# A change to a kernel

A Trainium2 kernel in Tile. Each change is traced through the code before it is run; then its result is given, and at the end why.

## The inputs

From the reference program:

~~~python
D_MODEL = 1024
BATCH = 1
SEQ = 512
DEPTH = 2
N_MIXERS = 2
N_CONV = (DEPTH + 1) // 2
N_ATTN = DEPTH // 2
CONV_WIDTH = 31
N_HEADS = 8
HEAD_DIM = D_MODEL // (2 * N_HEADS)
V_DIM = 2 * HEAD_DIM
Q_BLOCK = 128
NUM_BUCKETS = 32
MAX_EXACT = NUM_BUCKETS // 2
MAX_DISTANCE = 128
D_FF = int(math.ceil(8 * D_MODEL / 3 / 256) * 256)
PLE_DIM = 256
EPS = 1e-6
kernel_name = "hybrid_conformer_diffattn_trunk"
_drawn_inputs = setup_inputs
def setup_inputs(seed: int = 0) -> dict:
    key = jax.random.key(seed)
    ks = iter(jax.random.split(key, 64))
    f32 = jnp.float32
    def nrm(shape, scale):
        return jax.random.normal(next(ks), shape, f32) * scale
    def gain(shape):
        return 1.0 + nrm(shape, 0.05)
    D = D_MODEL
    return {
        "x": nrm((BATCH, SEQ, D), 1.0),
        "p": nrm((DEPTH, BATCH, SEQ, PLE_DIM), 1.0),
        "conv_norm_g": gain((N_CONV, D)),
        "conv_w_pw1": nrm((N_CONV, D, 2 * D), D ** -0.5),
        "conv_b_pw1": nrm((N_CONV, 2 * D), 0.02),
        "conv_dw_w": nrm((N_CONV, CONV_WIDTH, D), CONV_WIDTH ** -0.5),
        "conv_dw_b": nrm((N_CONV, D), 0.02),
        "conv_ln_g": gain((N_CONV, D)),
        "conv_ln_b": nrm((N_CONV, D), 0.02),
        "conv_w_pw2": nrm((N_CONV, D, D), D ** -0.5),
        "conv_b_pw2": nrm((N_CONV, D), 0.02),
        "attn_norm_g": gain((N_ATTN, D)),
        "attn_w_qkv": nrm((N_ATTN, D, 3 * D), D ** -0.5),
        "attn_q_norm_g": gain((N_ATTN, HEAD_DIM)),
        "attn_k_norm_g": gain((N_ATTN, HEAD_DIM)),
        "attn_lambda_q1": nrm((N_ATTN, HEAD_DIM), 0.1),
        "attn_lambda_k1": nrm((N_ATTN, HEAD_DIM), 0.1),
        "attn_lambda_q2": nrm((N_ATTN, HEAD_DIM), 0.1),
        "attn_lambda_k2": nrm((N_ATTN, HEAD_DIM), 0.1),
        "attn_sub_norm_g": gain((N_ATTN, V_DIM)),
        "attn_w_o": nrm((N_ATTN, D, D), D ** -0.5),
        "rel_bias": nrm((NUM_BUCKETS, N_HEADS), 0.5),
        "ffn_norm_g": gain((DEPTH, D)),
        "ffn_w_gate": nrm((DEPTH, D, D_FF), D ** -0.5),
        "ffn_w_up": nrm((DEPTH, D, D_FF), D ** -0.5),
        "ffn_w_down": nrm((DEPTH, D_FF, D), D_FF ** -0.5),
        "ple_norm_g": gain((DEPTH, D)),
        "ple_w_gate": nrm((DEPTH, D, D), D ** -0.5),
        "ple_w_proj": nrm((DEPTH, PLE_DIM, D), PLE_DIM ** -0.5),
    }
def setup_inputs(seed=0):
    import zlib
    import numpy as np
    out = dict(_drawn_inputs(seed))
    spreads = {}
    factors = {'conv_b_pw1': 3.077,
     'conv_ln_b': 3.371,
     'attn_q_norm_g': 3.123,
     'attn_k_norm_g': 3.233,
     'attn_lambda_k1': 2.939,
     'attn_lambda_k2': 4.573,
     'attn_sub_norm_g': 2.749,
     'ple_norm_g': 5.69}
    for name, (base, spread) in spreads.items():
        noise = np.random.default_rng([zlib.crc32(name.encode()), seed]).standard_normal(out[name].shape)
        drawn = base * np.exp(spread * noise) if base else spread * noise
        out[name] = __import__('jax').numpy.asarray(drawn.astype(out[name].dtype))
    for name, factor in factors.items():
        out[name] = (out[name] * factor).astype(out[name].dtype)
    return out
~~~

## The kernel

This version passes the check below.

~~~python
import math
from contextlib import ExitStack
import numpy as np
import concourse.bass as bass
import concourse.tile as tile
from concourse import mybir
from concourse._compat import with_exitstack
from concourse.masks import make_identity
F32 = mybir.dt.float32
F32R = mybir.dt.float32r
AF = mybir.ActivationFunctionType
ALU = mybir.AluOpType
AX = mybir.AxisListType
PSUM = bass.MemoryType.PSUM
DRAM = bass.MemoryType.DRAM
P = 128
S = 512
D = 1024
NC = D // P
NH = 8
DH = 64
KW = 31
DFF = 2816
FC = DFF // P
PARTS = [(0, 8), (8, 8), (16, 6)]
EPS = 1e-6
LAMBDA_INIT = 0.8 - 0.6 * math.exp(-0.3 * 1)
NEG = -1.0e30
RW = 640
VEC = {}
_at = 0
for _n, _c in (
    ("conv_g", 8), ("b_pw1", 16), ("dw_b", 8), ("ln_g", 8), ("ln_b", 8), ("b_pw2", 8),
    ("attn_g", 8), ("ffn_g0", 8), ("ffn_g1", 8), ("ple_g0", 8), ("ple_g1", 8),
    ("sub_g", 1), ("q_g", 1), ("k_g", 1), ("dw_w", 8 * KW),
):
    VEC[_n] = (_at, _c)
    _at += _c
NV = _at
N_PW1, N_PROJ, N_PW2, N_PLE, N_V, N_QK, N_WO = 16, 2, 8, 8, 8, 16, 8
N_FFN = sum(2 * n + NC for _, n in PARTS)
PE_TAPS = (0, 5, 5, 6, 6, 6, 8, 14)
POOL_TAPS = (12, 11, 11, 11, 11, 11, 10, 6)
@with_exitstack
def trunk(ctx, tc, xT, pT, wts, vec, rel, onehot, lamv, out):
    nc = tc.nc
    V, A, G, T = nc.vector, nc.scalar, nc.gpsimd, nc.tensor
    pool = ctx.enter_context(tc.tile_pool(name="sb", bufs=1))
    psum = ctx.enter_context(tc.tile_pool(name="ps", bufs=1, space=PSUM))
    dram = ctx.enter_context(tc.tile_pool(name="dr", bufs=1, space=DRAM))
    uid = [0]
    def sb(shape, tag, bufs, dt=F32):
        uid[0] += 1
        return pool.tile(shape, dt, tag=tag, name=f"{tag}_{uid[0]}", bufs=bufs)
    def ps(tag, bufs, shape=(P, S)):
        uid[0] += 1
        return psum.tile(list(shape), F32, tag=tag, name=f"{tag}_{uid[0]}", bufs=bufs)
    mm = lambda: ps("mm", 4)
    sc = lambda: ps("sc", 2)
    tp = lambda: ps("tp", 2)
    wk = lambda dt=F32, shape=(P, S): sb(list(shape), "wk", 4, dt)
    big = lambda dt=F32, shape=(P, S): sb(list(shape), "big", 5, dt)
    f = lambda ap: ap.bitcast(F32)
    vt = sb([P, NV], "vec", 1)
    NVA = VEC["dw_w"][0]
    nc.scalar.dma_start(vt[:, :NVA], vec[:, :NVA])
    def col(name, i=0):
        a, _ = VEC[name]
        return vt[:, a + i : a + i + 1]
    ident = sb([P, P], "ident", 1)
    make_identity(nc, ident)
    ones = sb([P, P], "ones", 1)
    V.memset(ones, 1.0)
    mhalf = sb([P, 8], "mhalf", 1)
    V.memset(mhalf, -0.5)
    wnext = [0]
    def weight(n=1024, pieces=1, between=()):
        i = wnext[0]
        wnext[0] += 1
        raw = sb([P, 1024], "wraw", 2)
        hi = sb([P, 1024], "whi", 4, F32R)
        lo = sb([P, 1024], "wlo", 4, F32R)
        for k in range(pieces):
            cut = slice(k * n // pieces, (k + 1) * n // pieces)
            nc.sync.dma_start(raw[:, cut], wts[i, :, cut])
            if k < len(between):
                between[k]()
            A.copy(hi[:, cut], raw[:, cut])
            V.tensor_tensor(lo[:, cut], raw[:, cut], f(hi[:, cut]), ALU.subtract)
        return hi, lo
    def mm3(acc, a, b, first, last):
        (ah, al), (bh, bl) = a, b
        T.matmul(acc, al, bh, start=first, stop=False)
        T.matmul(acc, ah, bl, start=False, stop=False)
        T.matmul(acc, ah, bh, start=False, stop=last)
    def wpart(w, k):
        return tuple(t[:, k * P : (k + 1) * P] for t in w)
    def both(t):
        return t[0], t[1]
    h = [sb([P, S], f"h{c}", 1) for c in range(NC)]
    def split_scaled(src, scale, hi, lo):
        A.activation(hi, src, AF.Copy, scale=scale)
        V.scalar_tensor_tensor(lo, src, scale, f(hi), ALU.mult, ALU.subtract)
    class Norm:
        def __init__(self, g, acc_engine=None):
            self.g, self.u, self.acc = g, [], sb([P, S], "acc", 1)
            self.eng = acc_engine or G
        def chunk(self, c):
            hi = sb([P, S], f"A{2 * c}", 1, F32R)
            lo = sb([P, S], f"A{2 * c + 1}", 1, F32R)
            split_scaled(h[c], col(self.g, c), hi, lo)
            self.u.append((hi, lo))
            if c == 0:
                A.activation(self.acc, h[c], AF.Square)
            else:
                sq = wk()
                A.activation(sq, h[c], AF.Square)
                self.eng.tensor_tensor(self.acc, self.acc, sq, ALU.add)
        def columns(self):
            t = tp()
            for b in range(4):
                T.matmul(t[:, b : b + 1], self.acc[:, b * P : (b + 1) * P], ones[:, 0:1], start=True, stop=True)
            return rsqrt_cols(t[:, 0:4], 4, 1.0 / D)
        def rows(self):
            r = sb([P, S], "rb", 1)
            A.copy(r, to_rows(self.columns()))
            return r
    def rsqrt_cols(src, n, inv):
        v = sb([P, 8], "v8", 2)
        V.tensor_scalar(v[:, :n], src, inv, EPS, ALU.mult, ALU.add)
        r = sb([P, 8], "r8", 2)
        G.tensor_tensor(r[:, :n], v[:, :n], mhalf[:, :n], ALU.pow)
        return r[:, :n]
    def to_rows(r):
        dg = wk()
        V.tensor_tensor(
            dg.rearrange("p (b t) -> p b t", b=4),
            ident.unsqueeze(1).to_broadcast([P, 4, P]),
            r.unsqueeze(2).to_broadcast([P, 4, P]),
            ALU.mult,
        )
        t = tp()
        T.matmul(t, ones, dg, start=True, stop=True)
        return t
    norm = Norm("conv_g", V)
    def load(c):
        return lambda: nc.sync.dma_start(h[c], xT[c])
    w0 = weight(pieces=2, between=(load(0),))
    norm.chunk(0)
    w1 = weight(pieces=2, between=(load(1), load(2)))
    pairs = [(w1, w0)]
    for c in range(3, NC):
        load(c)()
    nc.sync.dma_start(vt[:, NVA:], vec[:, NVA:])
    for c in range(1, NC):
        norm.chunk(c)
    NPE = max(PE_TAPS)
    dwh = sb([P, NC, NPE], "dwh", 1, F32R)
    dwl = sb([P, NC, NPE], "dwl", 1, F32R)
    dww = vt[:, VEC["dw_w"][0] : VEC["dw_w"][0] + NC * KW].rearrange("p (c j) -> p c j", c=NC)[:, :, 0:NPE]
    A.copy(dwh, dww)
    V.tensor_tensor(dwl, dww, f(dwh), ALU.subtract)
    def pfeatures(layer):
        raw = sb([P, 1024], "C0", 2)
        nc.scalar.dma_start(raw, pT[layer])
        hi, lo = sb([P, 1024], "C1", 2, F32R), sb([P, 1024], "C2", 2, F32R)
        A.copy(hi, raw)
        V.tensor_tensor(lo, raw, f(hi), ALU.subtract)
        return hi, lo
    def project(ph, m, w, o):
        acc = mm()
        for k in range(2):
            mm3(
                acc,
                wpart(w, 2 * (m % 4) + k),
                tuple(t[:, k * S : (k + 1) * S] for t in ph),
                k == 0,
                k == 1,
            )
        A.copy(o, acc)
        return o
    y = []
    PAD = KW - 1
    ups = {}
    accs = {}
    dgs = [0]
    rb = None
    tmean = None
    def half(w):
        acc = mm()
        for k in range(NC):
            mm3(acc, wpart(w, k), norm.u[k], k == 0, k == NC - 1)
        return acc
    def wt(c, j):
        return col("dw_w", c * KW + j)
    def pe_taps(c):
        up = ups[c]
        acc = accs[c] = sc()
        if not PE_TAPS[c]:
            return
        uh = sb([P, S + PAD], "wth", 2, F32R)
        ul = sb([P, S + PAD], "wtl", 2, F32R)
        A.copy(uh, up)
        V.tensor_tensor(ul, up, f(uh), ALU.subtract)
        for j in range(PE_TAPS[c]):
            if j % 2 == 0:
                dg = sb([P, 4, P], f"D{dgs[0] % 8}", 1, F32R)
                dgs[0] += 1
            dh, dl = dg[:, j % 2 * 2], dg[:, j % 2 * 2 + 1]
            A.activation(dh, ident, AF.Copy, scale=f(dwh[:, c, j : j + 1]))
            A.activation(dl, ident, AF.Copy, scale=f(dwl[:, c, j : j + 1]))
            mm3(
                acc, (dh, dl), (uh[:, j : j + S], ul[:, j : j + S]),
                j == 0, j == PE_TAPS[c] - 1,
            )
    def other_taps(c):
        up, acc = ups[c], accs[c]
        tap = lambda j: up[:, j : j + S]
        a, b = PE_TAPS[c], PE_TAPS[c] + POOL_TAPS[c]
        pacc = wk()
        for j in range(a, b):
            if j == a:
                A.activation(pacc, tap(j), AF.Identity, scale=wt(c, j), bias=col("dw_b", c))
            else:
                pr = big()
                A.activation(pr, tap(j), AF.Copy, scale=wt(c, j))
                G.tensor_tensor(pacc, pacc, pr, ALU.add)
        if not a:
            V.tensor_scalar(acc, tap(b), wt(c, b), None, ALU.mult)
            b += 1
        for j in range(b, KW):
            V.scalar_tensor_tensor(acc, tap(j), wt(c, j), acc, ALU.mult, ALU.add)
        yc = sb([P, S], f"B{c}", 1)
        V.tensor_tensor(yc, acc, pacc, ALU.add)
        y.append(yc)
    def mean(c):
        T.matmul(tmean, ones, y[c], start=(c == 0), stop=(c == NC - 1))
    for c in range(NC):
        wa, wg = pairs[c]
        if c == 0:
            pg, pa = half(wg), half(wa)
            rb = norm.rows()
            tmean = tp()
        if c + 1 < NC:
            pairs.append((weight(), weight())[::-1])
        if c > 0:
            pg = half(wg)
            pe_taps(c - 1)
            pa = half(wa)
        tg, ta = big(), big()
        V.tensor_tensor(tg, pg, rb, ALU.mult)
        A.activation(tg, tg, AF.Sigmoid, bias=col("b_pw1", 8 + c))
        V.tensor_tensor(ta, pa, rb, ALU.mult)
        up = ups[c] = sb([P, S + PAD], f"C{c % 4}", 2)
        G.memset(up[:, :PAD], 0.0)
        V.scalar_tensor_tensor(up[:, PAD:], ta, col("b_pw1", c), tg, ALU.add, ALU.mult)
        if c > 0:
            other_taps(c - 1)
        if c > 1:
            mean(c - 2)
    pe_taps(NC - 1)
    mean(NC - 2)
    other_taps(NC - 1)
    mean(NC - 1)
    tvar = sc()
    for c in range(NC):
        V.scalar_tensor_tensor(y[c], tmean, -1.0 / D, y[c], ALU.mult, ALU.add)
        sq = wk()
        A.activation(sq, y[c], AF.Square)
        T.matmul(tvar, ones, sq, start=(c == 0), stop=(c == NC - 1))
    vs = sb([P, 8], "v8", 2)
    junk = wk()
    for b in range(4):
        V.tensor_tensor_reduce(
            out=junk[:, b * P : (b + 1) * P], in0=tvar[:, b * P : (b + 1) * P], in1=ident,
            scale=1.0, scalar=0.0, op0=ALU.mult, op1=ALU.add, accum_out=vs[:, b : b + 1],
        )
    lrow = to_rows(rsqrt_cols(vs[:, 0:4], 4, 1.0 / D))
    pp = []
    scr1 = dram.tile([NC, P, S], F32, tag="pp1", name="pp1")
    for layer in range(2):
        ph = pfeatures(layer)
        for m in range(NC):
            if m % 4 == 0:
                w = weight()
            if layer == 0:
                pp.append(project(ph, m, w, sb([P, S], f"D{m}", 1)))
            else:
                nc.scalar.dma_start(scr1[m], project(ph, m, w, big()))
    z = []
    for c in range(NC):
        V.tensor_tensor(y[c], y[c], lrow, ALU.mult)
        A.activation(y[c], y[c], AF.Silu, scale=col("ln_g", c), bias=col("ln_b", c))
        hi = sb([P, S], f"A{2 * c}", 1, F32R)
        lo = sb([P, S], f"A{2 * c + 1}", 1, F32R)
        A.copy(hi, y[c])
        V.tensor_tensor(lo, y[c], f(hi), ALU.subtract)
        z.append((hi, lo))
    def linear(n_in, src, consume, group0=1):
        m = 0
        while m < NC:
            g = group0 if m == 0 else 1
            ws = [weight(n_in * P) for _ in range(g)]
            accs = [mm() for _ in range(g)]
            for k in range(n_in):
                for w_, a_ in zip(ws, accs):
                    mm3(a_, wpart(w_, k), src[k], k == 0, k == n_in - 1)
            for i in range(g):
                consume(m + i, accs[i])
            m += g
    norm = Norm("ffn_g0")
    def add_conv(m, acc):
        V.scalar_tensor_tensor(h[m], acc, col("b_pw2", m), h[m], ALU.add, ALU.add)
        norm.chunk(m)
    linear(NC, z, add_conv, 3)
    def ffn(norm, after):
        rb = None
        for at, (f0, n) in enumerate(PARTS):
            hid = []
            for i in range(n):
                wg, wu = weight(), weight()
                pg, pu = mm(), mm()
                for k in range(NC):
                    mm3(pg, wpart(wg, k), norm.u[k], k == 0, k == NC - 1)
                for k in range(NC):
                    mm3(pu, wpart(wu, k), norm.u[k], k == 0, k == NC - 1)
                if rb is None:
                    rb = norm.rows()
                tg, tu = big(), big()
                V.tensor_tensor(tg, pg, rb, ALU.mult)
                A.activation(tg, tg, AF.Silu)
                V.tensor_tensor(tu, pu, rb, ALU.mult)
                V.tensor_tensor(tu, tu, tg, ALU.mult)
                hl = sb([P, 2, S], f"B{i}", 1, F32R)
                A.copy(hl[:, 0], tu)
                V.tensor_tensor(hl[:, 1], tu, f(hl[:, 0]), ALU.subtract)
                hid.append((hl[:, 0], hl[:, 1]))
            def add(m, acc):
                V.tensor_tensor(h[m], acc, h[m], ALU.add)
                if at == len(PARTS) - 1:
                    after.chunk(m)
            linear(n, hid, add, 2)
    def ple(norm, pp, after):
        rb = []
        def gate(m, acc):
            if not rb:
                rb.append(norm.rows())
            t = big()
            V.tensor_tensor(t, acc, rb[0], ALU.mult)
            A.activation(t, t, AF.Sigmoid)
            V.tensor_tensor(t, t, pp[m], ALU.mult)
            V.tensor_tensor(h[m], h[m], t, ALU.add)
            after(m)
        linear(NC, norm.u, gate)
    n2 = Norm("ple_g0")
    ffn(norm, n2)
    norm = Norm("attn_g")
    ple(n2, pp, norm.chunk)
    rl = sb([33, NH], "rl", 1)
    V.memset(rl, 1.0)
    nc.scalar.dma_start(rl[0:32, :], rel)
    oh = sb([33, RW], "C0", 2)
    nc.scalar.dma_start(oh, onehot)
    brow = sb([NH, RW], "C1", 2)
    for k in range(2):
        t = tp()
        T.matmul(t[0:NH, 0 : RW // 2], rl, oh[:, k * (RW // 2) : (k + 1) * (RW // 2)], start=True, stop=True)
        V.tensor_copy(brow[:, k * (RW // 2) : (k + 1) * (RW // 2)], t[0:NH, 0 : RW // 2])
    scr = dram.tile([NH, RW], F32, tag="scr", name="scr")
    nc.scalar.dma_start(scr, brow)
    def bias(hd):
        b = sb([P, S], "bias", 2)
        nc.scalar.dma_start(b, bass.AP(scr.tensor, scr.offset + hd * RW, [[1, P], [1, S]]))
        return b
    lv = wk(F32, (P, 4, DH))
    nc.scalar.dma_start(lv, bass.AP(lamv.tensor, lamv.offset, [[0, P], [DH, 4], [1, DH]]))
    V.tensor_tensor(lv[:, 0:2], lv[:, 0:2], lv[:, 2:4], ALU.mult)
    lam = sb([P, 4], "lam", 1)
    V.tensor_reduce(out=lam[:, 0:2], in_=lv[:, 0:2], op=ALU.add, axis=AX.X)
    A.activation(lam[:, 0:2], lam[:, 0:2], AF.Exp)
    V.tensor_tensor(lam[:, 2:3], lam[:, 1:2], lam[:, 0:1], ALU.subtract)
    V.tensor_scalar(lam[:, 3:4], lam[:, 2:3], -LAMBDA_INIT, None, ALU.add)
    mlam = lam[:, 3:4]
    gains = sb([P, 2], "gains", 1)
    V.tensor_scalar(gains[:, 0:1], col("q_g"), float(DH) ** -0.5, None, ALU.mult)
    V.tensor_scalar(gains[:, 1:2], col("sub_g"), 1.0 - LAMBDA_INIT, None, ALU.mult)
    u = norm.u
    rcol = [None]
    def slab():
        ws = [weight() for _ in range(4)]
        return [
            tuple(t[:, j * S : (j + 1) * S] for t in ws[k])
            for k in range(4)
            for j in range(2)
        ]
    def tokens(ws, tb):
        acc = mm()
        for k in range(NC):
            a = tuple(t[:, tb * P : (tb + 1) * P] for t in u[k])
            mm3(acc, a, ws[k], k == 0, k == NC - 1)
        if rcol[0] is None:
            r = sb([P, 4], "rcol", 1)
            V.tensor_copy(r, norm.columns())
            rcol[0] = r
        return acc, rcol[0][:, tb : tb + 1]
    val = {}
    for s in range(2):
        ws = slab()
        for tb in range(4):
            acc, r = tokens(ws, tb)
            vt_ = sb([P, 4, 2, P], f"B{4 * s + tb}", 1, F32R)
            a3 = acc.rearrange("p (h d) -> p h d", h=4)
            A.activation(vt_[:, :, 0, :], a3, AF.Copy, scale=r)
            V.scalar_tensor_tensor(vt_[:, :, 1, :], a3, r, f(vt_[:, :, 0, :]), ALU.mult, ALU.subtract)
            for i in range(4):
                val[4 * s + i, tb] = vt_[:, i].rearrange("p a d -> p (a d)")
    qk = {}
    def unit(pair, ws, tb):
        if tb == 0:
            qk[pair] = [sb([P, 2, S], f"C{i}", 2, F32R) for i in range(4)]
        acc, r = tokens(ws, tb)
        q = big()
        A.activation(q, acc, AF.Copy, scale=r)
        sq = wk()
        G.tensor_tensor(sq, q, q, ALU.mult)
        ss = sb([P, 8], "v8", 2)
        V.tensor_reduce(out=ss, in_=sq.rearrange("p (g d) -> p g d", g=8), op=ALU.add, axis=AX.X)
        rs = rsqrt_cols(ss, 8, 1.0 / DH)
        q3 = q.rearrange("p (g d) -> p g d", g=8)
        G.tensor_tensor(q3, q3, rs.unsqueeze(2).to_broadcast([P, 8, DH]), ALU.mult)
        return pair, tb, q
    def unit_end(pair, tb, q):
        qh, ql, kh, kl = qk[pair]
        t = tp()
        for i in range(4):
            T.transpose(t[:, i * P : (i + 1) * P], q[:, i * P : (i + 1) * P], ident)
        t4 = t.rearrange("p (h c t) -> p h c t", h=2, c=2)
        for c, g, hi, lo in ((0, gains[:, 0:1], qh, ql), (1, col("k_g"), kh, kl)):
            cut = slice(tb * P, (tb + 1) * P)
            A.activation(hi[:, :, cut], t4[:, :, c], AF.Copy, scale=g)
            V.scalar_tensor_tensor(lo[:, :, cut], t4[:, :, c], g, f(hi[:, :, cut]), ALU.mult, ALU.subtract)
    biases = {}
    state = {}
    def stage_s(hd, qb):
        if qb == 0:
            biases[hd] = bias(hd)
        b = biases[hd]
        n = (qb + 1) * P
        brev = bass.AP(b.tensor, b.offset + (S - 1) - (S - n), [list(b.ap[0]), [-1, n]])
        qh, ql, kh, kl = qk[hd // 2]
        i = hd % 2
        es, st = [], sb([P, 8], "st", 4)
        for c in range(2):
            rows = slice(c * DH, (c + 1) * DH)
            cut = slice(qb * P, (qb + 1) * P)
            acc = sc()
            mm3(
                acc[:, :n],
                (qh[rows, i, cut], ql[rows, i, cut]),
                (kh[rows, i, 0:n], kl[rows, i, 0:n]),
                True, True,
            )
            e = big()
            V.tensor_tensor_reduce(
                out=e[:, :n], in0=acc[:, :n], in1=brev, scale=-1.0, scalar=3.0e38,
                op0=ALU.add, op1=ALU.min, accum_out=st[:, c : c + 1],
            )
            A.activation(e[:, :n], e[:, :n], AF.Exp, scale=-1.0, bias=st[:, c : c + 1], accum_out=st[:, 2 + c : 3 + c])
            es.append(e)
        V.reciprocal(st[:, 4:6], st[:, 2:4])
        V.tensor_tensor(st[:, 6:7], st[:, 5:6], mlam, ALU.mult)
        V.tensor_scalar(es[1][:, :n], es[1][:, :n], st[:, 6:7], None, ALU.mult)
        V.scalar_tensor_tensor(es[0][:, :n], es[0][:, :n], st[:, 4:5], es[1][:, :n], ALU.mult, ALU.add)
        state[hd, qb] = es[0]
    def stage_t(hd, qb):
        w_ = state[hd, qb]
        n = (qb + 1) * P
        t = tp()
        for k in range(qb + 1):
            T.transpose(t[:, k * P : (k + 1) * P], w_[:, k * P : (k + 1) * P], ident)
        hi, lo = sb([P, S], "wth", 2, F32R), sb([P, S], "wtl", 2, F32R)
        A.copy(hi[:, :n], t[:, :n])
        V.tensor_tensor(lo[:, :n], t[:, :n], f(hi[:, :n]), ALU.subtract)
        state[hd, qb] = hi, lo
    oacc = {}
    osb = {}
    def stage_a(hd, qb):
        if qb % 2 == 0:
            oacc[hd, qb // 2] = mm()
        o = oacc[hd, qb // 2][:, (qb % 2) * 2 * P : (qb % 2 + 1) * 2 * P]
        hi, lo = state[hd, qb]
        for k in range(qb + 1):
            cut = slice(k * P, (k + 1) * P)
            T.matmul(o, hi[:, cut], val[hd, k], start=(k == 0), stop=False)
            T.matmul(o[:, 0:P], lo[:, cut], val[hd, k][:, 0:P], start=False, stop=(k == qb))
        if qb % 2 == 1:
            if qb == 1:
                osb[hd] = sb([P, S], f"D{hd}", 1)
            half = osb[hd][:, (qb // 2) * 2 * P : (qb // 2 + 1) * 2 * P].rearrange("p (a d) -> p a d", a=2)
            t4 = oacc[hd, qb // 2].rearrange("p (a c d) -> p a c d", a=2, c=2)
            A.copy(half, t4[:, :, 1])
            V.tensor_tensor(half, t4[:, :, 0], half, ALU.add)
        if qb == 3:
            o_ = osb[hd]
            sq = wk()
            A.activation(sq, o_, AF.Square)
            ss = sb([P, 8], "v8", 2)
            V.tensor_reduce(out=ss[:, 0:4], in_=sq.rearrange("p (g d) -> p g d", g=4), op=ALU.add, axis=AX.X)
            rs = rsqrt_cols(ss[:, 0:4], 4, 1.0 / P)
            o3 = o_.rearrange("p (g d) -> p g d", g=4)
            G.tensor_tensor(o3, o3, rs.unsqueeze(2).to_broadcast([P, 4, P]), ALU.mult)
    ot = {}
    def stage_o(hd):
        t = tp()
        for i in range(4):
            T.transpose(t[:, i * P : (i + 1) * P], osb[hd][:, i * P : (i + 1) * P], ident)
        hi = sb([P, S], f"A{2 * hd}", 1, F32R)
        lo = sb([P, S], f"A{2 * hd + 1}", 1, F32R)
        split_scaled(t, gains[:, 1:2], hi, lo)
        ot[hd] = (hi, lo)
    def attention(heads):
        todo = [(hd, qb) for hd in heads for qb in range(4)]
        for n in range(len(todo) + 3):
            if n < len(todo):
                stage_s(*todo[n])
            if 0 <= n - 2 < len(todo):
                stage_t(*todo[n - 2])
            if 0 <= n - 3 < len(todo):
                stage_a(*todo[n - 3])
            yield
    def drive(gen, n):
        for _ in range(n):
            next(gen, None)
    steps = attention(range(NH))
    waiting = None
    for pair in range(4):
        ws = slab()
        for tb in range(4):
            now = unit(pair, ws, tb)
            if waiting:
                unit_end(*waiting)
            waiting = now
            if pair > 0:
                drive(steps, 2)
    unit_end(*waiting)
    for hd in range(5):
        stage_o(hd)
    for hd in range(5, NH):
        drive(steps, 4 if hd < NH - 1 else 99)
        stage_o(hd)
    for m in range(NC):
        pp[m] = sb([P, S], f"D{m}", 1)
        nc.scalar.dma_start(pp[m], scr1[m])
    norm = Norm("ffn_g1")
    def add_attn(m, acc):
        V.tensor_tensor(h[m], acc, h[m], ALU.add)
        norm.chunk(m)
    linear(NC, [ot[hd] for hd in range(NH)], add_attn, 4)
    n2 = Norm("ple_g1")
    ffn(norm, n2)
    def store(m):
        nc.sync.dma_start(out[m], h[m])
    ple(n2, pp, store)
def _stationary(w):
    k, n = w.shape
    return w.reshape(k // P, P, n // P, P).transpose(2, 1, 0, 3).reshape(n // P, P, k)
def _moving(w):
    return w.reshape(4, 2, P, S).transpose(0, 2, 1, 3).reshape(4, P, 2 * S)
def _onehot():
    i = np.arange(RW)
    n = i - (P - 1)
    m = np.maximum(n, 1).astype(np.float32)
    large = 16 + (np.log(m / np.float32(16)) / np.float32(math.log(8)) * np.float32(16)).astype(np.int32)
    b = np.where(n < 16, np.maximum(n, 0), np.minimum(large, 31))
    oh = np.zeros((33, RW), np.float32)
    keep = n >= 0
    oh[b[keep], i[keep]] = 1.0
    oh[32, ~keep] = NEG
    return oh
def _layout(a):
    def pad(t):
        return np.concatenate([t, np.zeros(t.shape[:2] + (1024 - t.shape[2],), t.dtype)], 2) if t.shape[2] < 1024 else t
    tiles = []
    pw1 = _stationary(a["conv_w_pw1"][0])
    for c in range(NC):
        tiles += [pw1[8 + c], pw1[c]]
    def proj(i):
        t = _stationary(a["ple_w_proj"][i])
        return [t[4 * j : 4 * j + 4].transpose(1, 0, 2).reshape(P, 1024) for j in range(2)]
    def ffn(i):
        g, u = _stationary(a["ffn_w_gate"][i]), _stationary(a["ffn_w_up"][i])
        r = []
        for f0, n in PARTS:
            for c in range(f0, f0 + n):
                r += [g[c], u[c]]
            r += list(pad(_stationary(a["ffn_w_down"][i][f0 * P : (f0 + n) * P])))
        return r
    tiles += proj(0) + proj(1)
    tiles += list(_stationary(a["conv_w_pw2"][0]))
    tiles += ffn(0)
    tiles += list(_stationary(a["ple_w_gate"][0]))
    qkv = a["attn_w_qkv"][0]
    for s in range(2):
        tiles += list(_moving(qkv[:, 2 * D + s * S : 2 * D + (s + 1) * S]))
    for pr in range(4):
        cols = []
        for hd in (2 * pr, 2 * pr + 1):
            cols += [qkv[:, hd * P : (hd + 1) * P], qkv[:, D + hd * P : D + (hd + 1) * P]]
        tiles += list(_moving(np.concatenate(cols, 1)))
    tiles += list(_stationary(a["attn_w_o"][0]))
    tiles += ffn(1)
    tiles += list(_stationary(a["ple_w_gate"][1]))
    def chunks(v):
        return v.reshape(-1, P).T
    vecs = {
        "conv_g": a["conv_norm_g"][0], "b_pw1": a["conv_b_pw1"][0], "dw_b": a["conv_dw_b"][0],
        "ln_g": a["conv_ln_g"][0], "ln_b": a["conv_ln_b"][0], "b_pw2": a["conv_b_pw2"][0],
        "attn_g": a["attn_norm_g"][0], "ffn_g0": a["ffn_norm_g"][0], "ffn_g1": a["ffn_norm_g"][1],
        "ple_g0": a["ple_norm_g"][0], "ple_g1": a["ple_norm_g"][1], "sub_g": a["attn_sub_norm_g"][0],
        "q_g": np.tile(a["attn_q_norm_g"][0], 2), "k_g": np.tile(a["attn_k_norm_g"][0], 2),
    }
    cols = [chunks(vecs[n]) for n in VEC if n != "dw_w"]
    cols.append(a["conv_dw_w"][0].T.reshape(NC, P, KW).transpose(1, 0, 2).reshape(P, NC * KW))
    return {
        "xT": a["x"][0].T.reshape(NC, P, S),
        "pT": a["p"][:, 0].transpose(0, 2, 1).reshape(2, 2, P, S).transpose(0, 2, 1, 3).reshape(2, P, 2 * S),
        "wts": np.stack(tiles),
        "vec": np.concatenate(cols, 1),
        "rel": a["rel_bias"],
        "onehot": _onehot(),
        "lamv": np.stack([a[f"attn_lambda_{n}"][0] for n in ("q1", "q2", "k1", "k2")]),
    }
def kernel(**inputs):
    import concourse.bacc as bacc
    from concourse.bass_utils import run_bass_kernel_spmd
    arrays = {k: np.ascontiguousarray(v) for k, v in _layout({k: np.asarray(v) for k, v in inputs.items()}).items()}
    nc = bacc.Bacc("TRN2", target_bir_lowering=False, num_devices=1)
    ins = {
        k: nc.dram_tensor(f"in_{k}", v.shape, mybir.dt.from_np(v.dtype), kind="ExternalInput").ap()
        for k, v in arrays.items()
    }
    out = nc.dram_tensor("out_t", (NC, P, S), F32, kind="ExternalOutput").ap()
    with tile.TileContext(nc) as tc:
        trunk(tc, *ins.values(), out)
    r = run_bass_kernel_spmd(nc, [{f"in_{k}": v for k, v in arrays.items()}], core_ids=[0])
    got = np.asarray(r.results[0]["out_t"])
    return np.ascontiguousarray(got.reshape(D, S).T)[None]
~~~

## The check

Each version is built for the chip and then run in the instruction-level simulator with its race detector on. The run must end, and the outputs must be finite and agree with the reference within bounds. A version can fail by a data race, a semaphore race, a deadlock, NaN or inf, wrong values, a read of memory that it has not written, or a refusal by the build. The simulator fills memory that was never written with NaN and refuses most reads of bytes that still belong to an earlier tile. Tile gives a tile its slot at its first write; tiles of one tag take their slots in the order in which the code first writes them, while other ready work may be reordered; a deadlock over slots is found when the kernel is built.

## Change 1, to the kernel above

~~~diff
--- before.py
+++ after.py
@@ -1,4 +1,5 @@
 import math
+from functools import partial
 from contextlib import ExitStack
 import numpy as np
 import concourse.bass as bass
@@ -39,8 +40,8 @@
 NV = _at
 N_PW1, N_PROJ, N_PW2, N_PLE, N_V, N_QK, N_WO = 16, 2, 8, 8, 8, 16, 8
 N_FFN = sum(2 * n + NC for _, n in PARTS)
-PE_TAPS = (0, 5, 5, 6, 6, 6, 8, 14)
-POOL_TAPS = (12, 11, 11, 11, 11, 11, 10, 6)
+PE_TAPS = (0, 5, 5, 6, 6, 7, 10, 18)
+POOL_TAPS = (12, 11, 11, 11, 11, 11, 10, 5)
 @with_exitstack
 def trunk(ctx, tc, xT, pT, wts, vec, rel, onehot, lamv, out):
     nc = tc.nc
@@ -142,7 +143,7 @@
         t = tp()
         T.matmul(t, ones, dg, start=True, stop=True)
         return t
-    norm = Norm("conv_g", V)
+    norm = Norm("conv_g")
     def load(c):
         return lambda: nc.sync.dma_start(h[c], xT[c])
     w0 = weight(pieces=2, between=(load(0),))
@@ -161,13 +162,13 @@
     A.copy(dwh, dww)
     V.tensor_tensor(dwl, dww, f(dwh), ALU.subtract)
     def pfeatures(layer):
-        raw = sb([P, 1024], "C0", 2)
-        nc.scalar.dma_start(raw, pT[layer])
+        raw = sb([P, 1024], "wraw", 2)
+        nc.sync.dma_start(raw, pT[layer])
         hi, lo = sb([P, 1024], "C1", 2, F32R), sb([P, 1024], "C2", 2, F32R)
         A.copy(hi, raw)
         V.tensor_tensor(lo, raw, f(hi), ALU.subtract)
         return hi, lo
-    def project(ph, m, w, o):
+    def project(ph, m, w, o, step=lambda: None):
         acc = mm()
         for k in range(2):
             mm3(
@@ -177,6 +178,7 @@
                 k == 0,
                 k == 1,
             )
+            step()
         A.copy(o, acc)
         return o
     y = []
@@ -184,6 +186,7 @@
     ups = {}
     accs = {}
     dgs = [0]
+    parts = {}
     rb = None
     tmean = None
     def half(w):
@@ -194,14 +197,10 @@
     def wt(c, j):
         return col("dw_w", c * KW + j)
     def pe_taps(c):
-        up = ups[c]
         acc = accs[c] = sc()
         if not PE_TAPS[c]:
             return
-        uh = sb([P, S + PAD], "wth", 2, F32R)
-        ul = sb([P, S + PAD], "wtl", 2, F32R)
-        A.copy(uh, up)
-        V.tensor_tensor(ul, up, f(uh), ALU.subtract)
+        uh, ul = parts[c]
         for j in range(PE_TAPS[c]):
             if j % 2 == 0:
                 dg = sb([P, 4, P], f"D{dgs[0] % 8}", 1, F32R)
@@ -222,7 +221,7 @@
             if j == a:
                 A.activation(pacc, tap(j), AF.Identity, scale=wt(c, j), bias=col("dw_b", c))
             else:
-                pr = big()
+                pr = sb([P, S], f"C{2 + j % 2}", 2)
                 A.activation(pr, tap(j), AF.Copy, scale=wt(c, j))
                 G.tensor_tensor(pacc, pacc, pr, ALU.add)
         if not a:
@@ -251,9 +250,13 @@
         V.tensor_tensor(tg, pg, rb, ALU.mult)
         A.activation(tg, tg, AF.Sigmoid, bias=col("b_pw1", 8 + c))
         V.tensor_tensor(ta, pa, rb, ALU.mult)
-        up = ups[c] = sb([P, S + PAD], f"C{c % 4}", 2)
+        up = ups[c] = sb([P, S + PAD], f"C{c % 2}", 2)
         G.memset(up[:, :PAD], 0.0)
         V.scalar_tensor_tensor(up[:, PAD:], ta, col("b_pw1", c), tg, ALU.add, ALU.mult)
+        if PE_TAPS[c]:
+            parts[c] = sb([P, S + PAD], "wth", 2, F32R), sb([P, S + PAD], "wtl", 2, F32R)
+            A.copy(parts[c][0], up)
+            V.tensor_tensor(parts[c][1], up, f(parts[c][0]), ALU.subtract)
         if c > 0:
             other_taps(c - 1)
         if c > 1:
@@ -277,16 +280,11 @@
         )
     lrow = to_rows(rsqrt_cols(vs[:, 0:4], 4, 1.0 / D))
     pp = []
-    scr1 = dram.tile([NC, P, S], F32, tag="pp1", name="pp1")
-    for layer in range(2):
-        ph = pfeatures(layer)
-        for m in range(NC):
-            if m % 4 == 0:
-                w = weight()
-            if layer == 0:
-                pp.append(project(ph, m, w, sb([P, S], f"D{m}", 1)))
-            else:
-                nc.scalar.dma_start(scr1[m], project(ph, m, w, big()))
+    ph = pfeatures(0)
+    for m in range(NC):
+        if m % 4 == 0:
+            w = weight()
+        pp.append(project(ph, m, w, sb([P, S], f"D{m}", 1)))
     z = []
     for c in range(NC):
         V.tensor_tensor(y[c], y[c], lrow, ALU.mult)
@@ -296,15 +294,19 @@
         A.copy(hi, y[c])
         V.tensor_tensor(lo, y[c], f(hi), ALU.subtract)
         z.append((hi, lo))
-    def linear(n_in, src, consume, group0=1):
+    def linear(n_in, src, consume, group0=1, before=None, after=None):
         m = 0
         while m < NC:
             g = group0 if m == 0 else 1
             ws = [weight(n_in * P) for _ in range(g)]
             accs = [mm() for _ in range(g)]
             for k in range(n_in):
+                if before:
+                    before(k)
                 for w_, a_ in zip(ws, accs):
                     mm3(a_, wpart(w_, k), src[k], k == 0, k == n_in - 1)
+                    if after:
+                        after()
             for i in range(g):
                 consume(m + i, accs[i])
             m += g
@@ -393,11 +395,13 @@
             for k in range(4)
             for j in range(2)
         ]
-    def tokens(ws, tb):
+    def tokens(ws, tb, between=()):
         acc = mm()
         for k in range(NC):
             a = tuple(t[:, tb * P : (tb + 1) * P] for t in u[k])
             mm3(acc, a, ws[k], k == 0, k == NC - 1)
+            if k < len(between):
+                between[k]()
         if rcol[0] is None:
             r = sb([P, 4], "rcol", 1)
             V.tensor_copy(r, norm.columns())
@@ -415,10 +419,10 @@
             for i in range(4):
                 val[4 * s + i, tb] = vt_[:, i].rearrange("p a d -> p (a d)")
     qk = {}
-    def unit(pair, ws, tb):
+    def unit(pair, ws, tb, between):
         if tb == 0:
             qk[pair] = [sb([P, 2, S], f"C{i}", 2, F32R) for i in range(4)]
-        acc, r = tokens(ws, tb)
+        acc, r = tokens(ws, tb, between)
         q = big()
         A.activation(q, acc, AF.Copy, scale=r)
         sq = wk()
@@ -518,44 +522,56 @@
         lo = sb([P, S], f"A{2 * hd + 1}", 1, F32R)
         split_scaled(t, gains[:, 1:2], hi, lo)
         ot[hd] = (hi, lo)
-    def attention(heads):
-        todo = [(hd, qb) for hd in heads for qb in range(4)]
-        for n in range(len(todo) + 3):
-            if n < len(todo):
-                stage_s(*todo[n])
-            if 0 <= n - 2 < len(todo):
-                stage_t(*todo[n - 2])
-            if 0 <= n - 3 < len(todo):
-                stage_a(*todo[n - 3])
-            yield
-    def drive(gen, n):
-        for _ in range(n):
-            next(gen, None)
-    steps = attention(range(NH))
+    todo = [(hd, qb) for hd in range(NH) for qb in range(4)]
+    stages = []
+    for n in range(len(todo) + 3):
+        for stage, at in ((stage_s, n), (stage_t, n - 2), (stage_a, n - 3)):
+            if 0 <= at < len(todo):
+                stages.append((n, partial(stage, *todo[at])))
+    def take(n):
+        got, stages[:n] = [s for _, s in stages[:n]], []
+        return got
     waiting = None
     for pair in range(4):
         ws = slab()
         for tb in range(4):
-            now = unit(pair, ws, tb)
+            between = take(6) if 4 * pair + tb > 4 else []
             if waiting:
-                unit_end(*waiting)
-            waiting = now
-            if pair > 0:
-                drive(steps, 2)
+                between.append(partial(unit_end, *waiting))
+            waiting = unit(pair, ws, tb, between)
     unit_end(*waiting)
-    for hd in range(5):
-        stage_o(hd)
-    for hd in range(5, NH):
-        drive(steps, 4 if hd < NH - 1 else 99)
-        stage_o(hd)
+    done = [0]
+    def step():
+        if stages:
+            n, s = stages.pop(0)
+            s()
+        else:
+            n = 99
+        while done[0] < NH and (n - 6) // 4 > done[0]:
+            stage_o(done[0])
+            done[0] += 1
+    ph = pfeatures(1)
+    pp = []
     for m in range(NC):
-        pp[m] = sb([P, S], f"D{m}", 1)
-        nc.scalar.dma_start(pp[m], scr1[m])
+        if m % 4 == 0:
+            w = weight()
+        step()
+        if m < 4:
+            o = sb([P, S], f"D{m}", 1)
+        elif m % 2 == 0:
+            o2 = sb([P, 2, S], "C0" if m == 4 else "C3", 2)
+            o = o2[:, 0]
+        else:
+            o = o2[:, 1]
+        pp.append(project(ph, m, w, o, step))
+    def heads_until(k):
+        while done[0] <= k:
+            step()
     norm = Norm("ffn_g1")
     def add_attn(m, acc):
         V.tensor_tensor(h[m], acc, h[m], ALU.add)
         norm.chunk(m)
-    linear(NC, [ot[hd] for hd in range(NH)], add_attn, 4)
+    linear(NC, ot, add_attn, 2, heads_until, step)
     n2 = Norm("ple_g1")
     ffn(norm, n2)
     def store(m):
@@ -595,7 +611,7 @@
                 r += [g[c], u[c]]
             r += list(pad(_stationary(a["ffn_w_down"][i][f0 * P : (f0 + n) * P])))
         return r
-    tiles += proj(0) + proj(1)
+    tiles += proj(0)
     tiles += list(_stationary(a["conv_w_pw2"][0]))
     tiles += ffn(0)
     tiles += list(_stationary(a["ple_w_gate"][0]))
@@ -607,6 +623,7 @@
         for hd in (2 * pr, 2 * pr + 1):
             cols += [qkv[:, hd * P : (hd + 1) * P], qkv[:, D + hd * P : D + (hd + 1) * P]]
         tiles += list(_moving(np.concatenate(cols, 1)))
+    tiles += proj(1)
     tiles += list(_stationary(a["attn_w_o"][0]))
     tiles += ffn(1)
     tiles += list(_stationary(a["ple_w_gate"][1]))
~~~

### Trace

1. The hunks, in order.
   - `partial` is imported. `PE_TAPS`/`POOL_TAPS` change, so `NPE` goes 14 to 18 and `dwh`/`dwl` grow.
   - The first `Norm` accumulates on GpSimd.
   - `pfeatures` takes `raw` from tag `wraw` and loads it on the sync queue. `project` gains `step`.
   - The hi/lo split of `up` moves from `pe_taps` into `parts[c]` (`wth`/`wtl`). `pr` moves from `big` to `C2`/`C3`, and `up` to `C0`/`C1`.
   - Layer-1 projection and `scr1` leave the early code. `linear` gains `before`/`after`, and `tokens`/`unit` gain `between`.
   - The attention generator becomes the list `stages`. Layer-1 `pp` is built late in `D0`-`D3`, `C0`, `C3`. `proj(1)` moves in `wts`.

2. Taps. Do the counts cover 31? For c=7: PE 0..17, GpSimd 18..22, VectorE 23..30. For c=5: 7, 11 and 13. For c=0: `if not a` writes `acc` from tap 12, then 13..30. `dww[..., 0:NPE]` reads 18 of 31 columns. At c=7, j runs to 17, so nine `dg` tiles rotate through eight `D` tags; the ninth waits for a matmul earlier in the same chain, which does not depend on it. Every tap is covered once.

3. SBUF in bytes per partition, since the pool is nearly full. vec 1,408; ident and ones 1,024; mhalf 32; wraw 8,192; whi and wlo 32,768; h 16,384; A 32,768; acc 2,048; wk 8,192; big 10,240; v8 and r8 128; rb 2,048; dwh and dwl 2 x 576 = 1,152; wth and wtl 4 x 2,176 = 8,704; D 16,384; B 32,768; C 8 x 4,096 = 32,768; rl 32; bias 4,096; lam, gains, rcol 96; st 128. The total is 211,360. The Trainium skill's SBUF page gives about 208 KiB usable, 212,992. It fits, with 256 bytes of growth.

4. Who writes `parts[c]` before `pe_taps` reads it? In iteration c, `G.memset(up[:, :PAD], 0.0)` and the VectorE write fill all 542 columns; then `A.copy(parts[c][0], up)` and the subtract follow. `pe_taps(c)` runs in iteration c+1, and c=0 returns first. `parts[3]` needs the slot of `parts[1]`, read by `pe_taps(1)` in iteration 2. Two slots suffice.

5. `up` in `C{c % 2}`, two slots each: `up(5)` replaces `up(1)`, whose last reads are in `other_taps(1)` during iteration 2. `pr` in `C2`/`C3` is consumed by the GpSimd add right after. `pfeatures(0)` takes `C1` and `C2` once these end, with no dependence back on itself.

6. GpSimd accumulation: `acc` and `sq` are SBUF, so no PSUM operand reaches that engine. Tile orders the chain. The `wk` ring of four drains in order.

7. Weight order. Calls: pw1 16, proj(0) 2, pw2 8, the first ffn, ple, V slabs 8, QK slabs 16, then `project` takes two (m=0, 4), then W_o. `_layout` now gives `proj(0)`, pw2, ..., QK, `proj(1)`, W_o. The indices agree.

8. Stage schedule. n=0,1 give one stage, n=2 two, n=3..31 three, n=32,33 two, n=34 one: 96. `take(6)` runs for units 5..15: 66 stages, ending after s(23) and t(21). `between` holds at most 7 items against `NC` = 8 slots in `tokens`, so none is dropped. In `got, stages[:n] = ...` the right side is built first, so nothing is lost.

9. Are `qk` bytes written before `stage_s`? s(0) is in unit 5, and `unit_end(0,3)` was called in unit 4. s(16), index 43, falls in unit 12; pair 2 tb 0 ended in unit 10 at the latest. s(18) and s(19), indices 49 and 52, fall in unit 13, after tb 3 ended in unit 12. s(24) and later follow the last `unit_end`. All are written first.

10. `qk` slots: pair 2's first write, `unit_end(2,0)`, is in unit 9 after 30 stages, which include s(7), the last read of pair 0. Pair 3's is in unit 13 after 54 stages, past s(15). Then `ph` takes pair 2's `C1`/`C2` slots; s(23), the last reader, was emitted in unit 15. The `C0` and `C3` tiles at m=4 and 6 take pair 2's others, while pair 3 stays in place.

11. `big`, five slots: could the new order overfill it? At s(n) the live tiles are `es[0]` of n-2 and n-1, two new ones and the previous unit's `q`: five. The new `q` is written after `unit_end` releases the old one. Nothing exceeds five. In the late part no `q` exists and `project` no longer uses `big`.

12. Layer-1 `pp` in `D0`..`D3` collides with `osb[0..3]`? The first `step()` pops index 66, n=23, and (23-6)//4 = 4, so `stage_o(0..3)` are issued before `A.copy(o, acc)` at m=0. Heads 4..7 keep `D4`..`D7`. The copy waits on reads already in the program, not on later ones.

13. `stage_o` writes `A{2*hd}`, formerly `u`. All `tokens` reads were emitted before `pfeatures(1)`. `stage_o(hd)` needs n >= 4hd+10, while the head's last `stage_a` is n = 4hd+6, so `osb` is complete.

14. `linear` over the dict `ot`: `heads_until(k)` steps until `done[0] > k` before `src[k]` is read. After 24 project steps, six stages remain; when the list empties, n=99 finishes heads 6 and 7. Later `step` calls do nothing, so no loop is endless.

15. PSUM: `mm` has four banks; two W_o accumulators plus one or two `oacc` fit. Interleaved accumulation groups lie in different tiles, hence different banks, which matters because the PSUM page says a starting matmul clears bits over its whole bank in the quadrants it writes. In the attention stages `tp` tiles are evacuated directly after each use, and `sc` still serves two softmax maps.

16. `norm.chunk` writes into `A` while `ot` still feeds later m. Those writes wait for matmuls whose weight copies and VectorE evacuations do not need the `A` slots and can be placed ahead. All stages are already emitted by the first `add_attn`, so none sits behind these writes. `wth`/`wtl` hold at most states n-3 and n-2: two.

17. The riskiest access is the late `pp` write into `D0`-`D3` and reused `C` slots; the `while done[0] < NH and (n - 6) // 4 > done[0]` loop and s(23) being emitted in unit 15 close it. No fault was found; the remaining doubt is a tight slot order under the builder. The forecast is a pass.

Verdict before the run: it passes the check (chance of passing: 87 in 100).

### Result

The version passed the check.

## Why change 1 passed

A near version deadlocked:

~~~text
DeadlockException: Deadlock detected!
Tile whi_1452_7270 (needed by I-7273, InstTensorCopy from kernel.py::89) is waiting for a slot of tag 'whi' of pool 'sb' (bufs=4); all of that tag's slots are held by whi_1425_7116, whi_1428_7122, whi_1431_7128, whi_1434_7134.
Tile D7_1408_7058 (needed by I-7059, InstTensorCopy from kernel.py::501) is waiting for a slot of tag 'D7' of pool 'sb' (bufs=1); all of that tag's slots are held by D7_1394_7008.
Tile wraw_1465_7347 (needed by I-7350, InstDMACopy from kernel.py::86) is waiting for a slot of tag 'wraw' of pool 'sb' (bufs=2); all of that tag's slots are held by wraw_1451_7269, wraw_1458_7308.
[cut]
~~~

From that version to this one:

~~~diff
--- before.py
+++ after.py
@@ -163,6 +163,6 @@
     V.tensor_tensor(dwl, dww, f(dwh), ALU.subtract)
     def pfeatures(layer):
-        raw = sb([P, 1024], "C0", 2)
-        nc.scalar.dma_start(raw, pT[layer])
+        raw = sb([P, 1024], "wraw", 2)
+        nc.sync.dma_start(raw, pT[layer])
         hi, lo = sb([P, 1024], "C1", 2, F32R), sb([P, 1024], "C2", 2, F32R)
         A.copy(hi, raw)
@@ -295,5 +295,5 @@
         V.tensor_tensor(lo, y[c], f(hi), ALU.subtract)
         z.append((hi, lo))
-    def linear(n_in, src, consume, group0=1):
+    def linear(n_in, src, consume, group0=1, before=None, after=None):
         m = 0
         while m < NC:
@@ -302,6 +302,10 @@
             accs = [mm() for _ in range(g)]
             for k in range(n_in):
+                if before:
+                    before(k)
                 for w_, a_ in zip(ws, accs):
                     mm3(a_, wpart(w_, k), src[k], k == 0, k == n_in - 1)
+                    if after:
+                        after()
             for i in range(g):
                 consume(m + i, accs[i])
@@ -539,8 +543,9 @@
     done = [0]
     def step():
-        if not stages:
-            return
-        n, s = stages.pop(0)
-        s()
+        if stages:
+            n, s = stages.pop(0)
+            s()
+        else:
+            n = 99
         while done[0] < NH and (n - 6) // 4 > done[0]:
             stage_o(done[0])
@@ -552,14 +557,20 @@
             w = weight()
         step()
-        pp.append(project(ph, m, w, sb([P, S], f"D{m}", 1), step))
-    while stages:
-        step()
-    for hd in range(done[0], NH):
-        stage_o(hd)
+        if m < 4:
+            o = sb([P, S], f"D{m}", 1)
+        elif m % 2 == 0:
+            o2 = sb([P, 2, S], "C0" if m == 4 else "C3", 2)
+            o = o2[:, 0]
+        else:
+            o = o2[:, 1]
+        pp.append(project(ph, m, w, o, step))
+    def heads_until(k):
+        while done[0] <= k:
+            step()
     norm = Norm("ffn_g1")
     def add_attn(m, acc):
         V.tensor_tensor(h[m], acc, h[m], ALU.add)
         norm.chunk(m)
-    linear(NC, [ot[hd] for hd in range(NH)], add_attn, 4)
+    linear(NC, ot, add_attn, 2, heads_until, step)
     n2 = Norm("ple_g1")
     ffn(norm, n2)
~~~

The easiest place to break is the `D` tags, one slot each, shared by a head's `osb[hd]` and late `pp[m]`.

In the near version every `pp[m]` took `D{m}`. Its `project` loop made 24 steps, stages 66 to 89 counted from 0. The first write of `osb[7]` is in `stage_a(7, 1)`, stage 92, run by the later `while stages:` loop. So `pp[7]` was first written before `osb[7]`, and is read only by the last `ple`. That `ple` needs the W_o product, which needs `ot[7]`, made from `osb[7]`: a cycle.

The message fits: `D7_1408_7058`, needed by I-7059, waits on `D7_1394_7008`. It prints no source text; counting the near diff's lines puts kernel.py::501 at `A.copy(half, t4[:, :, 1])`. That makes the waiter `osb[7]`. The holder is `pp[7]`: the numbers 1394 and 1408 in the names come from `uid`, and the code makes exactly 14 tiles after `pp[7]` up to and including `osb[7]`. The `whi` and `wraw` waits are likely downstream.

The rule, stated with the check, is that tiles of a tag are first written in code order; the code supplies the cycle.

Here `if m < 4:` limits `pp` to `D0`-`D3`. The first `step()` pops n=23, so `stage_o(0)` to `stage_o(3)` are emitted before the first `A.copy(o, acc)`. `pp[4]` to `pp[7]` use `C0` and `C3`, so `D7` holds no late `pp` tile.

On a chip. No chip run of this version is shown, and a pass in the simulator leaves that open.

The trace in hindsight. The forecast was right. Step 12 decided it: `D0`-`D3` are read out before late `pp` is written, and "Heads 4..7 keep `D4`..`D7`". Step 14 is false where it says "n=99 finishes heads 6 and 7": the last stage has n=34, and (34-6)//4 = 7 exceeds 6, so head 6 is emitted there and n=99 adds only head 7. The conclusion stands, as both precede their `src[k]` reads. The result settles step 17's doubt about slot order under the builder, and that the 211,360 bytes of step 3 fit.

To carry over. When a late tile shares a one-slot tag with tiles of work still being emitted step by step, count which is first written first, and check that the holder's last read does not depend on the waiter.
